# A change to a kernel

A Trainium2 kernel in raw Bass. Each change is traced through the code before it is run; then its result is given, and at the end why.

## The inputs

From the reference program:

~~~python
D_MODEL = 1024
BATCH = 1
SEQ = 2048
DEPTH = 1
MIX_WIDTH = D_MODEL
ATT_WIDTH = MIX_WIDTH // 2
CONV_WIDTH = MIX_WIDTH - ATT_WIDTH
ATT_HEADS = 4
ATT_DH = ATT_WIDTH // (2 * ATT_HEADS)
ATT_VH = 2 * ATT_DH
CONV_GROUPS = 8
CONV_K = 3
D_FF = ((8 * D_MODEL // 3 + 255) // 256) * 256
N_BUCKETS = 32
MAX_DISTANCE = 128
Q_BLOCK = 128
EPS = 1e-6
IN_WIDTH = 3 * ATT_WIDTH + 3 * CONV_WIDTH
kernel_name = 'hybrid_diffattn_shortconv_encoder'
_drawn_inputs = setup_inputs
def setup_inputs(seed: int = 0) -> dict:
    key = jax.random.key(seed)
    ks = jax.random.split(key, 20)
    f32 = jnp.float32
    nrm = lambda k, shape, scale: jax.random.normal(k, shape, f32) * scale
    return {
        'x': jax.random.normal(ks[0], (BATCH, SEQ, D_MODEL), f32),
        'norm_mix_g': 1.0 + nrm(ks[1], (DEPTH, D_MODEL), 0.02),
        'w_in': nrm(ks[2], (DEPTH, D_MODEL, IN_WIDTH), D_MODEL ** -0.5),
        'lambda_q1': nrm(ks[3], (DEPTH, ATT_DH), 0.1),
        'lambda_k1': nrm(ks[4], (DEPTH, ATT_DH), 0.1),
        'lambda_q2': nrm(ks[5], (DEPTH, ATT_DH), 0.1),
        'lambda_k2': nrm(ks[6], (DEPTH, ATT_DH), 0.1),
        'subln_g': 1.0 + nrm(ks[7], (DEPTH, ATT_VH), 0.02),
        'rel_bias': nrm(ks[8], (N_BUCKETS, ATT_HEADS), 0.5),
        'conv_w': nrm(ks[9], (DEPTH, CONV_K, CONV_WIDTH), CONV_K ** -0.5),
        'w_out': nrm(ks[10], (DEPTH, MIX_WIDTH, D_MODEL), MIX_WIDTH ** -0.5),
        'norm_ffn_g': 1.0 + nrm(ks[11], (DEPTH, D_MODEL), 0.02),
        'w_gate': nrm(ks[12], (DEPTH, D_MODEL, D_FF), D_MODEL ** -0.5),
        'w_up': nrm(ks[13], (DEPTH, D_MODEL, D_FF), D_MODEL ** -0.5),
        'w_down': nrm(ks[14], (DEPTH, D_FF, D_MODEL), D_FF ** -0.5),
        'final_g': 1.0 + nrm(ks[15], (D_MODEL,), 0.02),
    }
def setup_inputs(seed=0):
    import zlib
    import numpy as np
    out = dict(_drawn_inputs(seed))
    spreads = {}
    factors = {'lambda_q1': 4.691,
     'lambda_k1': 3.414,
     'lambda_q2': 8.0,
     'subln_g': 5.848,
     'norm_ffn_g': 4.87,
     'final_g': 2.859}
    for name, (base, spread) in spreads.items():
        noise = np.random.default_rng([zlib.crc32(name.encode()), seed]).standard_normal(out[name].shape)
        drawn = base * np.exp(spread * noise) if base else spread * noise
        out[name] = __import__('jax').numpy.asarray(drawn.astype(out[name].dtype))
    for name, factor in factors.items():
        out[name] = (out[name] * factor).astype(out[name].dtype)
    return out
~~~

## The kernel

This version passes the check below. Parts that the changes do not touch are left out, as marked.

~~~python
from contextlib import ExitStack
import concourse.bass as bass
from concourse import mybir
from concourse.alu_op_type import AluOpType as ALU
FP32 = mybir.dt.float32
F32R = mybir.dt.float32r
ACT = mybir.ActivationFunctionType
AXIS = mybir.AxisListType
P = 128
BANK = 512
SEQ, D = 2048, 1024
HEADS, DH = 4, 64
D_FF = 2816
EPS = 1e-6
LAM_INIT = 0.2
KT = D // P
# ... lines 17 to 21 left out
F_CHUNKS = D_FF // P
# ... lines 23 to 27 left out
def build(nc, x, norm_mix_g, w_in, lambda_q1, lambda_k1, lambda_q2, lambda_k2, subln_g, rel_bias, conv_w,
# ... lines 29 to 36 left out
    with ExitStack() as kept:
        def sem(name):
            return kept.enter_context(nc.semaphore(name))
        def keep(name, shape, dt=FP32):
            return kept.enter_context(nc.sbuf_tensor(name, shape, dt))
        identity = keep("identity", [P, P])
# ... lines 43 to 68 left out
        projected = front.enter_context(nc.psum_tensor("projected", [P, 4 * BANK], FP32))
        u_turned = front.enter_context(nc.psum_tensor("u_turned", [P, 2, KT, P], FP32))
# ... lines 71 to 118 left out
        scores = mid.enter_context(nc.psum_tensor("scores", [P, 2, HALF], FP32))
        tile_turned = mid.enter_context(nc.psum_tensor("tile_turned", [P, 2, 4, P], FP32))
        o_sum = mid.enter_context(nc.psum_tensor("o_sum", [P, BANK], FP32))
        o_norm = mid.enter_context(nc.psum_tensor("o_norm", [P, BANK], FP32))
# ... lines 123 to 173 left out
        def at(offset, name, shape, dt=FP32):
            return nc.alloc_sbuf_tensor_at(name, shape, dt, offset=origin + offset)
        SLOT = 16384
        tail = 7 * SLOT
        z_slot = [[at(SLOT * k + 8192 * n, f"z_{'hi' if n == 0 else 'lo'}_{k}", [P, 4, BANK], F32R) for n in range(2)] for k in range(7)]
        o_part = [at(3 * SLOT + 32768 * n, f"o_part_{'hi' if n == 0 else 'lo'}", [P, KT, D], F32R) for n in range(2)]
        o_raw = at(0, "o_raw", [P, KT, D])
        m_part = [at(tail + 8192 * n, f"m_part_{'hi' if n == 0 else 'lo'}", [P, 2, KT, P], F32R) for n in range(2)]
# ... lines 182 to 203 stand in the diff
        out_gain = at(4 * SLOT, "out_gain", [P, D])
        sink = at(5 * SLOT, "sink", [P, 4, D])
        row_sumsq = at(tail + 94208, "row_sumsq", [P, 16])
        row_mean = at(tail + 94272, "row_mean", [P, 16])
        row_rstd = at(tail + 94336, "row_rstd", [P, 16])
        y_sumsq = at(tail + 94400, "y_sumsq", [P, 16])
        y_mean = at(tail + 94464, "y_mean", [P, 16])
        y_rstd = at(tail + 94528, "y_rstd", [P, 16])
        banks = back_psum.enter_context(nc.psum_tensor("banks", [P, 8, BANK], FP32))
        back_psum.close()
        o_sums = [banks[:, 2 * n:2 * n + 2].rearrange("p b n -> p (b n)") for n in range(2)]
        z_turned = [banks[:, 4 + 2 * n:6 + 2 * n].rearrange("p b (k q) -> p (b k) q", q=P) for n in range(2)]
        c_bank = [banks[:, b] for b in (0, 1, 4, 5)]
        BANK_OF = (0, 1, 0, 2, 3, 2, 3)
        y_banks = [banks[:, b:b + 2].rearrange("p b n -> p (b n)") for b in (2, 6, 0, 4)]
        rows_dram = nc.dram_tensor("rows_x", (SEQ, D), FP32, kind="Internal").ap()
        z_dram = nc.dram_tensor("z_blocks", (2, 7, 4, P, BANK), FP32, kind="Internal").ap()
        hid_dram = nc.dram_tensor("hidden_t", (F_CHUNKS, P, SEQ), FP32, kind="Internal").ap()
        ORDER = [8 * half + i + 4 * b for half in range(2) for i in range(4) for b in range(2)]
        N_ROWS = len(ORDER)
        STEPS = 2 * F_CHUNKS
        mid_done = sem("mid_done")
        o_loaded = [sem(f"o_loaded_{i}") for i in range(KT)]
        m_loaded = [sem(f"m_loaded_{i}") for i in range(2)]
        rows_loaded = [sem(f"rows_loaded_{i}") for i in range(2)]
        rows_stored = [sem(f"rows_stored_{i}") for i in range(2)]
        ffn_gain_loaded, out_gain_loaded = sem("ffn_gain_loaded"), sem("out_gain_loaded")
        o_hi_ready, o_lo_ready, m_hi_ready, m_lo_ready = map(sem, ("o_hi_ready", "o_lo_ready", "m_hi_ready", "m_lo_ready"))
        o_summed, rows_added, row_sumsq_ready, row_mean_ready, row_rstd_ready = map(
            sem, ("o_summed", "rows_added", "row_sumsq_ready", "row_mean_ready", "row_rstd_ready"))
        z_ready, z_turned_ready, zt_ready, zt_sum_ready = map(sem, ("z_ready", "z_turned_ready", "zt_ready", "zt_sum_ready"))
# ... lines 235 to 241 stand in the diff
        hid_loaded = [sem(f"hid_loaded_{i}") for i in range(2)]
        down_loaded = [sem(f"down_loaded_{i}") for i in range(2)]
        y_rows_loaded = [sem(f"y_rows_loaded_{i}") for i in range(8)]
        f_hi_ready, f_lo_ready, y_ready, y_added = map(sem, ("f_hi_ready", "f_lo_ready", "y_ready", "y_added"))
        y_sumsq_ready, y_mean_ready, y_rstd_ready, out_ready = map(sem, ("y_sumsq_ready", "y_mean_ready", "y_rstd_ready", "out_ready"))
# ... lines 247 to 250 left out
        def _(sp):
# ... lines 252 to 254 left out
            def load_x(sb, j):
                sp.wait_ge(u_ready, 4 * sb + j + 1)
                rows = x_rows[sb * BANK + j * P:sb * BANK + (j + 1) * P, :] if isinstance(sb, int) else x_rows[bass.ds(sb * BANK + j * P, P), :]
# ... lines 258 to 326 left out
            def load_q(h, b):
                sp.wait_ge(q_ready, 4 * h + b + 1)
                for half in range(2):
                    src = qkv_dram[bass.ds(h + b // 4, 1), :, (b % 4) * BANK:(b % 4 + 1) * BANK]
                    sp.dma_start(q_stage[half * DH:(half + 1) * DH], src.rearrange("o (c r) s -> r (o c) s", c=2)).then_inc(q_loaded, 16)
            def load_k(h, j):
                sp.wait_ge(k_ready, 4 * h + j + 1)
                for half in range(2):
                    src = qkv_dram[bass.ds(h + HEADS, 1), :, j * BANK:(j + 1) * BANK]
# ... lines 336 to 382 left out
            def load_rows(n):
                i = ORDER[n]
                if n >= 2:
                    sp.wait_ge(rows_stored[n % 2], 16 * (n // 2))
                    sp.wait_ge(z_ready, n - 1)
                sp.dma_start(rows[:, n % 2], x_rows[i * P:(i + 1) * P, :]).then_inc(rows_loaded[n % 2], 16)
            def store_rows(n):
                i = ORDER[n]
                sp.wait_ge(rows_added, n + 1)
                sp.dma_start(rows_dram[i * P:(i + 1) * P, :], rows[:, n % 2]).then_inc(rows_stored[n % 2], 16)
            def store_z(pair):
                half, column = pair // 4, pair % 4 * P
# ... lines 395 to 402 stand in the diff
            load_m(1)
            for kt in range(1, KT):
                sp.dma_start(o_raw[:, kt], w_out[0, kt * P:(kt + 1) * P, :]).then_inc(o_loaded[kt], 16)
# ... lines 406 to 424 stand in the diff
                if n in (10, 11, 12, 13):
                    if n == 10:
                        sp.wait_ge(z_stored[0], 16 * 28)
                    else:
                        sp.wait_ge(z_lo_ready, n - 10)
                    sp.dma_start(z_stage[0][:, :, :], z_dram[0, n - 10].rearrange("k p t -> p k t")).then_inc(z_loaded[0], 16)
            def store_hid(half, step, chunk, b):
# ... lines 432 to 472 stand in the diff
                    if group >= 2:
                        sp.wait_ge(out_stored[slot], 16)
                    sp.dma_start(y_rows[:, slot], rows_dram[i * P:(i + 1) * P, :]).then_inc(y_rows_loaded[slot], 16)
            def load_down(group, chunk, slot, wait=True):
                if wait:
                    sp.wait_ge(f_lo_ready, 2 * (F_CHUNKS * group + chunk) - 2)
                sp.dma_start(hid_raw[:, slot], hid_dram[bass.ds(chunk, 1), :, group * BANK:(group + 1) * BANK].rearrange("o p t -> p (o t)")
                             ).then_inc(hid_loaded[slot], 16)
# ... lines 481 to 486 stand in the diff
            store_hid(1, STEPS - 1, F_CHUNKS - 1, 1)
            sp.wait_ge(product_ready, 7 * STEPS)
            load_y_rows(0)
            sp.dma_start(out_gain[:, :], final_g[0:1, :].to_broadcast([P, D])).then_inc(out_gain_loaded, 16)
            with sp.Fori(1, F_CHUNKS // 2) as pair:
                load_down(0, 2 * pair, 0)
                load_down(0, 2 * pair + 1, 1)
            for group in range(1, 4):
                if group == 2:
                    sp.wait_ge(hid_stored[0], 16 + 16 * STEPS)
# ... lines 497 to 506 left out
        def _(pool):
# ... lines 508 to 531 left out
            with pool.Fori(0, HEADS - 1) as h:
                for t in LATER:
                    attention_step(h, t)
            for t in LATER:
                attention_step(HEADS - 1, t)
            pool.sem_inc(mid_done, 1)
# ... lines 538 to 574 stand in the diff
                    pool.wait_ge(y_mean_ready, n + 1)
                    nc.gpsimd.tensor_tensor(y_rstd[:, n:n + 1], y_mean[:, n:n + 1], neg_half[:, 0:1], ALU.pow).then_inc(y_rstd_ready, 1)
                for j in range(4):
                    n = 4 * group + j
# ... lines 579 to 581 left out
        def _(act):
# ... lines 583 to 588 left out
            def square(sb, j):
                act.wait_ge(x_loaded[j % 2], 32 * sb + 16 * (j // 2) + 16)
                nc.scalar.activation(conv_y[:, (j % 2) * D:(j % 2 + 1) * D], x_tile[:, j % 2], ACT.Square,
                                     accum_out=sumsq[:, j:j + 1]).then_inc(sumsq_ready, 1)
# ... lines 593 to 676 left out
            def exponential(h, t, part):
                rows = exp_0[:, t % 4] if part == 0 else exp_1[:, t % 2]
                act.wait_ge(neg_max_ready, 32 * h + 2 * t + part + 1)
                nc.scalar.activation(rows, rows, ACT.Exp, bias=neg_max[:, t % 2, part:part + 1],
                                     accum_out=exp_sum[:, part, t % 16:t % 16 + 1]).then_inc(exp_ready, 1)
# ... lines 682 to 741 left out
            def split_m(n):
                act.wait_ge(m_loaded[n % 2], 32 * (n // 2) + 32)
                if n >= 2:
                    act.wait_ge(o_summed, n - 1)
                nc.scalar.activation(m_part[0][:, n % 2], m_raw[:, n % 2], ACT.Copy).then_inc(m_hi_ready, 1)
            def split_o(kt):
                act.wait_ge(o_loaded[kt], 16)
# ... lines 749 to 757 stand in the diff
                if pair and n % 2 == 0:
                    act.wait_ge(z_stored[(pair - 1) // 4], 16 * 7 * ((pair - 1) % 4 + 1))
                nc.scalar.activation(zt[:, n % 2], z_turned[n % 2], ACT.Copy).then_inc(zt_ready, 1)
            def split_z(half, k, stage, loads):
                act.wait_ge(z_loaded[stage], 16 * loads)
# ... lines 763 to 774 stand in the diff
            def copy_p_0(step):
                act.wait_ge(product_ready, 7 * step + 1)
                nc.scalar.activation(p_0[:, :], c_bank[0], ACT.Copy).then_inc(p_0_ready, 1)
            def silu_first(step):
                act.wait_ge(product_ready, 7 * step + 3)
                act.wait_ge(hid_ready, 2 * step - 1 + 2)
                nc.scalar.activation(silu_0[:, :], c_bank[0], ACT.Silu).then_inc(silu_0_ready, 1)
# ... lines 782 to 793 stand in the diff
            split_m(0)
            for kt in range(KT):
                split_o(kt)
            split_m(1)
            for n in range(N_ROWS):
                square_rows(n)
                if n + 2 < N_ROWS:
# ... lines 801 to 831 stand in the diff
                if parts_used:
                    act.wait_ge(y_ready, 4 * n - 4)
                nc.scalar.activation(hid_part[slot][0][:, :], hid_raw[:, slot], ACT.Copy).then_inc(f_hi_ready, 1)
                act.wait_ge(down_loaded[slot], 8 * F_CHUNKS * group + 8 * (chunk - slot) + 16)
                nc.scalar.activation(down_part[slot][0][:, :], down_raw[:, slot], ACT.Copy).then_inc(f_hi_ready, 1)
            def square_y(group, j):
                n = 4 * group + j
                act.wait_ge(y_added, n + 1)
                nc.scalar.activation(sink[:, j], y_rows[:, n % 8], ACT.Square, accum_out=y_sumsq[:, n:n + 1]).then_inc(y_sumsq_ready, 1)
            copy_p_0(STEPS - 1)
# ... lines 842 to 858 left out
        def _(dve):
# ... lines 860 to 992 left out
            def attention_step(h, t):
# ... lines 994 to 1000 left out
                for what in DVE_ORDER[t % 4].split():
# ... lines 1002 to 1007 left out
                    if what == "r" and exists(h, t, -1):
                        tb, slot = (t - 1) % 16, (t - 1) % 2
# ... lines 1010 to 1050 left out
            def split_m(n):
                dve.wait_ge(m_hi_ready, n + 1)
                nc.vector.tensor_tensor(m_part[1][:, n % 2], m_raw[:, n % 2], m_part[0][:, n % 2].bitcast(FP32),
                                        ALU.subtract).then_inc(m_lo_ready, 1)
            def split_o(kt):
                dve.wait_ge(o_hi_ready, kt + 1)
                nc.vector.tensor_tensor(o_part[1][:, kt], o_raw[:, kt], o_part[0][:, kt].bitcast(FP32),
                                        ALU.subtract).then_inc(o_lo_ready, 1)
            def add_rows(n):
                dve.wait_ge(o_summed, n + 1)
                dve.wait_ge(rows_loaded[n % 2], 16 * (n // 2) + 16)
                nc.vector.tensor_tensor(rows[:, n % 2], o_sums[n % 2], rows[:, n % 2], ALU.add).then_inc(rows_added, 1)
            def norm_rows(n):
# ... lines 1064 to 1077 stand in the diff
                dve.wait_ge(product_ready, 7 * step + product + 1)
                dve.wait_ge(combined, 5 * step + after + 5)
                nc.vector.tensor_tensor(out_tile[:, :], c_bank[bank], addend[:, :], ALU.add).then_inc(combined, 1)
            def make_u_2(step):
                dve.wait_ge(hid_ready, 2 + 2 * step)
                dve.wait_ge(p_0_ready, step + 1)
                combine(step, u_2, 1, 1, p_0, 0)
            def make_u_3(step):
                combine(step, u_3, 3, 2, u_2, U2)
            def make_c_22(step):
                combine(step, up_1, 4, 3, u_3, U3)
            def make_c_21(step):
                combine(step, up_0, 5, 2, u_2, U2)
            def make_c_12(step):
                combine(step, u_2, 6, 3, u_2, U2)
            def hidden(step, b):
                if b == 0:
                    dve.wait_ge(silu_0_ready, step + 1)
                    dve.wait_ge(combined, 5 * step + C21 + 5)
                else:
# ... lines 1098 to 1104 stand in the diff
                    if k == 3:
                        make_u_3(step)
                    if k == 4:
                        make_c_22(step)
                    if k == 5:
                        make_c_21(step)
# ... lines 1111 to 1120 stand in the diff
                split_o(kt)
            split_m(1)
            for n in range(N_ROWS):
                add_rows(n)
                if n + 2 < N_ROWS:
                    split_m(n + 2)
# ... lines 1127 to 1164 stand in the diff
                nc.vector.tensor_tensor(hid_part[slot][1][:, :], hid_raw[:, slot], hid_part[slot][0][:, :].bitcast(FP32),
                                        ALU.subtract).then_inc(f_lo_ready, 1)
                dve.wait_ge(f_hi_ready, 2 * n + 2)
                nc.vector.tensor_tensor(down_part[slot][1][:, :], down_raw[:, slot], down_part[slot][0][:, :].bitcast(FP32),
                                        ALU.subtract).then_inc(f_lo_ready, 1)
            def add_y(group, j):
                n = 4 * group + j
                dve.wait_ge(y_ready, 4 * F_CHUNKS * group + 4 * (F_CHUNKS - 1) + j + 1)
                dve.wait_ge(y_rows_loaded[n % 8], 16 * (group // 2) + 16)
                nc.vector.tensor_tensor(y_rows[:, n % 8], y_banks[j], y_rows[:, n % 8], ALU.add).then_inc(y_added, 1)
            def mean_y(group, j):
                n = 4 * group + j
                dve.wait_ge(y_sumsq_ready, n + 1)
                nc.vector.tensor_scalar(y_mean[:, n:n + 1], y_sumsq[:, n:n + 1], 1.0 / D, EPS, ALU.mult, ALU.add).then_inc(y_mean_ready, 1)
            def norm_y(group, j):
                n = 4 * group + j
# ... lines 1181 to 1187 stand in the diff
            for group in range(4):
                for chunk in range(2, 6):
                    split_down(group, chunk, chunk % 2)
                    if group:
                        mean_y(group - 1, chunk - 2)
                        norm_y(group - 1, chunk - 2)
                with dve.Fori(3, F_CHUNKS // 2) as pair:
                    split_down(group, 2 * pair, 0)
                    split_down(group, 2 * pair + 1, 1)
# ... lines 1197 to 1206 left out
        def _(pe):
# ... lines 1208 to 1213 left out
            def product(bank, r, rows):
                for kt in range(KT):
                    for n, (w, u) in enumerate(((0, 0), (0, 1), (1, 0))):
                        last = nc.tensor.matmul(projected[:, bank * BANK:(bank + 1) * BANK], w_part[w][:, r, kt],
# ... lines 1218 to 1220 left out
            def turn_u(sb, j):
                pe.wait_ge(u_ready, 2 + 4 * sb + j + 1)
                pe.wait_ge(u_lo_ready, 4 * sb + j + 1)
                for kt in range(KT):
                    last = nc.tensor.transpose(u_turned[:, j % 2, kt], u_tile[:, j % 2, kt * P:(kt + 1) * P],
# ... lines 1226 to 1270 left out
            def turn_group(h, t, index):
# ... lines 1272 to 1277 left out
                for i in range(4):
# ... lines 1279 to 1282 left out
                    last = nc.tensor.transpose(turned_bank(h, t, index)[:, i], src, identity[:, :])
                last.then_inc(group_turned, 1)
            def value_part(h, t, e):
                for kt in range(2 * e, 2 * e + 2):
                    for n, (v, a) in enumerate(((0, 0), (0, 1), (1, 0))):
                        last = nc.tensor.matmul(o_sum[:, :], v_part[v][:, kt], a_t[a][:, kt],
# ... lines 1289 to 1299 left out
            def attention_step(h, t):
                groups = len(step_groups(h, t))
                for what in PE_ORDER[t % 4].split():
# ... lines 1303 to 1313 left out
                    if what == "M" and exists(h, t, -8):
                        pe.wait_ge(o_sq_ready, 4 * h + t // 4 - 1)
                        for j in range(4):
                            last = nc.tensor.matmul(o_norm[:, j:j + 1], o_sq[:, j * P:(j + 1) * P], mean_col[:, :], start=True, stop=True)
                        last.then_inc(o_mean_ready, 1)
                    if what == "R" and exists(h, t, -10):
                        pe.wait_ge(head_rstd_ready, 4 * h + t // 4 - 1)
                        for j in range(4):
                            last = nc.tensor.matmul(o_norm[:, j * P:(j + 1) * P], head_rstd[:, j:j + 1].to_broadcast([P, P]), identity[:, :],
# ... lines 1323 to 1338 left out
            def project_tile(n):
# ... lines 1340 to 1342 left out
                for kt in range(KT):
                    if n == 0:
                        pe.wait_ge(o_lo_ready, kt + 1)
                    for t, (m, w) in enumerate(((0, 0), (0, 1), (1, 0))):
                        for b in range(2):
                            last = nc.tensor.matmul(o_sums[n % 2][:, b * BANK:(b + 1) * BANK], m_part[m][:, n % 2, kt],
                                                    o_part[w][:, kt, b * BANK:(b + 1) * BANK], start=(kt == 0 and t == 0),
                                                    stop=(kt == KT - 1 and t == 2))
                last.then_inc(o_summed, 1)
            def turn_z(n):
                pe.wait_ge(z_ready, n + 1)
# ... lines 1354 to 1360 stand in the diff
                if fresh is not None:
                    pe.wait_ge(z_lo_ready, 7 * fresh + k + 1)
                if k == 0:
                    pe.wait_ge(silu_0_ready, step)
# ... lines 1365 to 1376 left out
                for kt in range(4):
                    for t, (w, z) in enumerate(((0, 0), (0, 1), (1, 0))):
                        last = nc.tensor.matmul(c_bank[BANK_OF[k]], w_slot[k][w][:, kt], z_slot[k][z][:, kt],
# ... lines 1380 to 1382 left out
            def first_product(k):
# ... lines 1384 to 1391 left out
                for kt in range(4):
                    for t, (w, z) in enumerate(((0, 0), (0, 1), (1, 0))):
                        last = nc.tensor.matmul(c_bank[BANK_OF[k]], w_slot[k][w][:, kt], z_slot[k][z][:, kt],
                                                start=(kt == 0 and t == 0 and k in (0, 1, 3, 4)), stop=(kt == 3 and t == 2),
                                                skip_group_check=True)
                last.then_inc(product_ready, 1)
            for n in range(N_ROWS):
# ... lines 1399 to 1410 stand in the diff
                for k in range(7):
                    block_product(step, k)
            for k in range(7):
                block_product(F_CHUNKS, k, 1)
            with pe.Fori(F_CHUNKS + 1, STEPS) as step:
                for k in range(7):
                    block_product(step, k)
            def down_chunk(group, chunk, slot, fresh=False, final=False):
                n = F_CHUNKS * group + chunk
                pe.wait_ge(f_lo_ready, 2 * n + 2)
                for j in range(4):
# ... lines 1422 to 1425 left out
                    for t, (h, w) in enumerate(((0, 0), (0, 1), (1, 0))):
                        for c in range(2):
                            last = nc.tensor.matmul(y_banks[j][:, c * BANK:(c + 1) * BANK], hid_part[slot][h][:, j * P:(j + 1) * P],
# ... lines 1429 to 1465 left out
~~~

## The check

Each version is built for the chip and then run in the instruction-level simulator with its race detector on. The run must end, and the outputs must be finite and agree with the reference within bounds. A version can fail by a data race, a semaphore race, a deadlock, NaN or inf, wrong values, a read of memory that it has not written, or a refusal by the build. The simulator fills memory that was never written with NaN and refuses most reads of bytes that still belong to an earlier tile.

## Change 1, to the kernel above

~~~diff
--- before.py
+++ after.py
@@ -182,22 +182,24 @@
         m_raw = at(tail + 16384, "m_raw", [P, 2, KT, P])
         ffn_gain = at(tail + 24576, "ffn_gain", [P, D])
         rows = at(tail + 28672, "rows", [P, 2, D])
-        z_tile = at(tail + 36864, "z_tile", [P, 2, D])
-        zt = at(tail + 45056, "zt", [P, 2, KT, P])
-        zt_sum = at(tail + 53248, "zt_sum", [P, 4, 4, P])
-        w_slot = [[at(tail + 4096 * k + 2048 * n, f"w_{'hi' if n == 0 else 'lo'}_{k}", [P, 4, P], F32R) for n in range(2)] for k in range(7)]
-        z_stage = [at(tail + 77824, "z_stage_0", [P, 4, BANK]), at(tail + 28672, "z_stage_1", [P, 4, BANK])]
+        z_tile = at(tail + 36864, "z_tile", [P, D])
+        zt = at(tail + 40960, "zt", [P, 2, KT, P])
+        zt_sum = at(tail + 49152, "zt_sum", [P, 4, 4, P])
+        w_at = [81920 + 4096 * k for k in range(3)] + [4096 * k for k in range(4)]
+        w_slot = [[at(tail + w_at[k] + 2048 * n, f"w_{'hi' if n == 0 else 'lo'}_{k}", [P, 4, P], F32R) for n in range(2)] for k in range(7)]
+        z_stage = [at(tail + 73728, "z_stage_0", [P, 4, BANK]), at(tail + 28672, "z_stage_1", [P, 4, BANK])]
+        p_0 = at(tail + 16384, "p_0", [P, BANK])
+        u_2 = at(tail + 18432, "u_2", [P, BANK])
+        u_3 = at(tail + 20480, "u_3", [P, BANK])
+        up_1 = at(tail + 22528, "up_1", [P, BANK])
+        up_0 = at(tail + 40960, "up_0", [P, BANK])
+        silu_0 = at(tail + 43008, "silu_0", [P, BANK])
         hid_stage = at(tail + 45056, "hid_stage", [P, 2, BANK])
-        u_3 = at(tail + 36864, "u_3", [P, BANK])
-        up_0 = at(tail + 38912, "up_0", [P, BANK])
-        up_1 = at(tail + 40960, "up_1", [P, BANK])
-        silu_0 = at(tail + 43008, "silu_0", [P, BANK])
-        gu_raw = at(tail + 61440, "gate_up_raw", [P, 2, KT, P])
-        w_sum = at(tail + 69632, "w_sum", [P, 4, 4, P])
-        p_0 = at(tail + 86016, "p_0", [P, BANK])
-        u_2 = at(tail + 88064, "u_2", [P, BANK])
-        down_raw = at(tail + 53248, "down_raw", [P, 2, D])
-        hid_raw = at(tail + 90112, "hid_raw", [P, 2, BANK])
+        g_raw = [at(tail + 57344, "gate_raw_0", [P, KT, P]), at(tail + 24576, "gate_raw_1", [P, KT, P])]
+        up_raw = [at(tail + 61440, "up_raw_0", [P, KT, P]), at(tail + 36864, "up_raw_1", [P, KT, P])]
+        w_sum = at(tail + 65536, "w_sum", [P, 4, 4, P])
+        down_raw = at(tail + 49152, "down_raw", [P, 2, D])
+        hid_raw = at(tail + 28672, "hid_raw", [P, 2, BANK])
         hid_part = [[at(SLOT * s + 2048 * n, f"hid_{'hi' if n == 0 else 'lo'}_{s}", [P, BANK], F32R) for n in range(2)] for s in range(2)]
         down_part = [[at(SLOT * s + 4096 + 4096 * n, f"down_{'hi' if n == 0 else 'lo'}_{s}", [P, D], F32R) for n in range(2)] for s in range(2)]
         y_rows = at(2 * SLOT, "y_rows", [P, 8, D])
@@ -235,7 +237,9 @@
         z_stored = [sem(f"z_stored_{i}") for i in range(2)]
         z_loaded = [sem(f"z_loaded_{i}") for i in range(2)]
         z_hi_ready, z_lo_ready = sem("z_hi_ready"), sem("z_lo_ready")
-        gu_loaded, w_sum_ready, w_hi_ready_2, w_lo_ready_2 = map(sem, ("gate_up_loaded", "w_sum_ready", "gate_up_hi_ready", "gate_up_lo_ready"))
+        z_placed = [sem(f"z_placed_{k}") for k in (4, 5, 6)]
+        gu_loaded = [sem(f"gate_up_loaded_{i}") for i in range(2)]
+        w_sum_ready, w_hi_ready_2, w_lo_ready_2 = map(sem, ("w_sum_ready", "gate_up_hi_ready", "gate_up_lo_ready"))
         product_ready, p_0_ready, combined, silu_0_ready, silu_1_ready, hid_ready = map(
             sem, ("product_ready", "p_0_ready", "combined", "silu_0_ready", "silu_1_ready", "hid_ready"))
         hid_stored = [sem(f"hid_stored_{i}") for i in range(2)]
@@ -395,8 +399,8 @@
                 sp.wait_ge(zt_ready, 2 * pair + 2)
                 for k, src in ((0, zt[:, 0, 0:4]), (2, zt[:, 0, 4:8]), (6, zt[:, 1, 4:8])):
                     sp.dma_start(z_dram[half, k, :, :, column:column + P].rearrange("k p t -> p k t"), src).then_inc(z_stored[half], 16)
-                for n, k in ((0, 4), (1, 1), (2, 3), (3, 5)):
-                    sp.wait_ge(zt_sum_ready, 4 * pair + n + 1)
+                for done, (n, k) in enumerate(((0, 4), (2, 3), (1, 1), (3, 5))):
+                    sp.wait_ge(zt_sum_ready, 4 * pair + done + 1)
                     sp.dma_start(z_dram[half, k, :, :, column:column + P].rearrange("k p t -> p k t"), zt_sum[:, n]).then_inc(z_stored[half], 16)
             load_m(0)
             sp.dma_start(o_raw[:, 0], w_out[0, 0:P, :]).then_inc(o_loaded[0], 16)
@@ -406,19 +410,21 @@
             load_rows(0)
             load_rows(1)
             sp.dma_start(ffn_gain[:, :], norm_ffn_g[0:1, :].to_broadcast([P, D])).then_inc(ffn_gain_loaded, 16)
-            def load_gate_up(step, chunk):
-                sp.wait_ge(w_lo_ready_2, 7 * step)
-                for n, w in enumerate((w_gate, w_up)):
-                    sp.dma_start(gu_raw[:, n], w[0].rearrange("(kt p) n -> p kt n", p=P)[:, :, bass.ds(chunk * P, P)]
-                                 ).then_inc(gu_loaded, 16)
+            def load_gate_up(chunk, slot):
+                for raw, w in ((g_raw, w_gate), (up_raw, w_up)):
+                    sp.dma_start(raw[slot][:, :, :], w[0].rearrange("(kt p) n -> p kt n", p=P)[:, :, bass.ds(chunk * P, P)]
+                                 ).then_inc(gu_loaded[slot], 16)
             for n in range(N_ROWS):
                 if n + 2 < N_ROWS:
                     load_m(n + 2)
                 if n == 2:
-                    for g, w in enumerate((w_gate, w_up)):
-                        sp.dma_start(gu_raw[:, g], w[0].rearrange("(kt p) n -> p kt n", p=P)[:, :, 0:P]).then_inc(gu_loaded, 16)
+                    load_gate_up(0, 0)
                 if n % 2 == 0 and n >= 2:
                     store_z(n // 2 - 1)
+                if n == N_ROWS - 1:
+                    sp.wait_ge(o_summed, N_ROWS)
+                    for k in (4, 5, 6):
+                        sp.dma_start(z_slot[k][1][:, :, :].bitcast(FP32), z_dram[0, k].rearrange("k p t -> p k t")).then_inc(z_placed[k - 4], 16)
                 store_rows(n)
                 if n + 2 < N_ROWS:
                     load_rows(n + 2)
@@ -432,41 +438,41 @@
                 sp.wait_ge(hid_ready, 2 + 2 * step + b + 1)
                 sp.dma_start(hid_dram[bass.ds(chunk, 1), :, half * HALF + b * BANK:half * HALF + (b + 1) * BANK].rearrange("o p t -> p (o t)"),
                              hid_stage[:, b]).then_inc(hid_stored[b], 16)
-            def load_z_late(k):
-                sp.wait_ge(z_lo_ready, k - 1)
-                if k == 4:
-                    sp.wait_ge(z_ready, N_ROWS)
-                    sp.wait_ge(rows_stored[0], 16 * (N_ROWS // 2))
-                    sp.wait_ge(rows_stored[1], 16 * (N_ROWS // 2))
-                sp.dma_start(z_stage[(k + 1) % 2][:, :, :], z_dram[0, k].rearrange("k p t -> p k t")).then_inc(z_loaded[(k + 1) % 2], 16)
             def load_z_next(k):
                 sp.wait_ge(z_lo_ready, 7 + k - 1)
                 sp.wait_ge(z_stored[1], 16 * 28)
+                sp.wait_ge(rows_stored[k % 2], 16 * (N_ROWS // 2))
                 sp.dma_start(z_stage[k % 2][:, :, :], z_dram[1, k].rearrange("k p t -> p k t")).then_inc(z_loaded[k % 2], 16)
-            load_z_late(4)
+            def gate_up_step(half, step, chunk, slot, next_chunk=None):
+                if next_chunk is not None:
+                    sp.wait_ge(w_lo_ready_2, 7 * step + 7)
+                    load_gate_up(next_chunk, slot)
+                store_hid(half, step, chunk, 0)
+                store_hid(half, step, chunk, 1)
+            sp.wait_ge(z_ready, N_ROWS)
+            sp.wait_ge(z_turned_ready, N_ROWS)
+            load_gate_up(1, 1)
             store_z(N_ROWS // 2 - 1)
-            load_z_late(5)
-            load_z_late(6)
+            gate_up_step(0, 0, 0, 0, 2)
+            with sp.Fori(0, F_CHUNKS // 2 - 2) as pair:
+                gate_up_step(0, 2 * pair + 1, 2 * pair + 1, 1, 2 * pair + 3)
+                gate_up_step(0, 2 * pair + 2, 2 * pair + 2, 0, 2 * pair + 4)
+            gate_up_step(0, F_CHUNKS - 3, F_CHUNKS - 3, 1, F_CHUNKS - 1)
+            load_z_next(0)
+            gate_up_step(0, F_CHUNKS - 2, F_CHUNKS - 2, 0, 0)
+            load_z_next(1)
+            sp.wait_ge(w_lo_ready_2, 7 * F_CHUNKS)
             load_gate_up(1, 1)
-            store_hid(0, 0, 0, 0)
-            store_hid(0, 0, 0, 1)
-            with sp.Fori(1, F_CHUNKS - 1) as chunk:
-                load_gate_up(chunk + 1, chunk + 1)
-                store_hid(0, chunk, chunk, 0)
-                store_hid(0, chunk, chunk, 1)
-            load_z_next(0)
-            load_z_next(1)
-            load_gate_up(F_CHUNKS, 0)
             for k in range(2, 5):
                 load_z_next(k)
             store_hid(0, F_CHUNKS - 1, F_CHUNKS - 1, 0)
             load_z_next(5)
             load_z_next(6)
             store_hid(0, F_CHUNKS - 1, F_CHUNKS - 1, 1)
-            with sp.Fori(0, F_CHUNKS - 1) as chunk:
-                load_gate_up(chunk + F_CHUNKS + 1, chunk + 1)
-                store_hid(1, chunk + F_CHUNKS, chunk, 0)
-                store_hid(1, chunk + F_CHUNKS, chunk, 1)
+            with sp.Fori(0, F_CHUNKS // 2 - 1) as pair:
+                gate_up_step(1, 2 * pair + F_CHUNKS, 2 * pair, 0, 2 * pair + 2)
+                gate_up_step(1, 2 * pair + 1 + F_CHUNKS, 2 * pair + 1, 1, 2 * pair + 3)
+            gate_up_step(1, STEPS - 2, F_CHUNKS - 2, 0)
             def load_y_rows(group):
                 for j in range(4):
                     slot, i = group % 2 * 4 + j, 4 * group + j
@@ -481,6 +487,7 @@
                 sp.dma_start(down_raw[:, slot], w_down[0, bass.ds(chunk * P, P), :]).then_inc(down_loaded[slot], 16)
             sp.wait_ge(hid_stored[0], 16 + 16 * F_CHUNKS)
             sp.wait_ge(hid_stored[1], 16 + 16 * F_CHUNKS)
+            sp.wait_ge(z_lo_ready, 14)
             load_down(0, 0, 0, False)
             load_down(0, 1, 1, False)
             store_hid(1, STEPS - 1, F_CHUNKS - 1, 0)
@@ -538,37 +545,8 @@
             def rsqrt_row(n):
                 pool.wait_ge(row_mean_ready, n + 1)
                 nc.gpsimd.tensor_tensor(row_rstd[:, n:n + 1], row_mean[:, n:n + 1], neg_half[:, 0:1], ALU.pow).then_inc(row_rstd_ready, 1)
-            def sum_z(pair):
-                pool.wait_ge(zt_ready, 2 * pair + 2)
-                if pair:
-                    pool.wait_ge(z_stored[(pair - 1) // 4], 16 * 7 * ((pair - 1) % 4 + 1))
-                b11, b21, b12, b22 = zt[:, 0, 0:4], zt[:, 0, 4:8], zt[:, 1, 0:4], zt[:, 1, 4:8]
-                t1, t2, t3, t4 = (zt_sum[:, n] for n in range(4))
-                nc.gpsimd.tensor_tensor(t1, b12, b11, ALU.subtract).then_inc(zt_sum_ready, 1)
-                pool.wait_ge(zt_sum_ready, 4 * pair + 1)
-                nc.gpsimd.tensor_tensor(t2, b22, t1, ALU.subtract).then_inc(zt_sum_ready, 1)
-                nc.gpsimd.tensor_tensor(t3, b22, b12, ALU.subtract).then_inc(zt_sum_ready, 1)
-                pool.wait_ge(zt_sum_ready, 4 * pair + 2)
-                nc.gpsimd.tensor_tensor(t4, b21, t2, ALU.subtract).then_inc(zt_sum_ready, 1)
-            def sum_weights(step):
-                pool.wait_ge(gu_loaded, 32 * step + 32)
-                a11, a12, a21, a22 = gu_raw[:, 0, 0:4], gu_raw[:, 0, 4:8], gu_raw[:, 1, 0:4], gu_raw[:, 1, 4:8]
-                s1, s2, s3, s4 = (w_sum[:, n] for n in range(4))
-                nc.gpsimd.tensor_tensor(s1, a21, a22, ALU.add).then_inc(w_sum_ready, 1)
-                pool.wait_ge(w_sum_ready, 4 * step + 1)
-                nc.gpsimd.tensor_tensor(s2, s1, a11, ALU.subtract).then_inc(w_sum_ready, 1)
-                nc.gpsimd.tensor_tensor(s3, a11, a21, ALU.subtract).then_inc(w_sum_ready, 1)
-                pool.wait_ge(w_sum_ready, 4 * step + 2)
-                nc.gpsimd.tensor_tensor(s4, a12, s2, ALU.subtract).then_inc(w_sum_ready, 1)
             for n in range(N_ROWS):
                 rsqrt_row(n)
-                if n % 2 == 0 and n >= 2:
-                    sum_z(n // 2 - 1)
-                if n == 4:
-                    sum_weights(0)
-            sum_z(N_ROWS // 2 - 1)
-            with pool.Fori(1, STEPS) as step:
-                sum_weights(step)
             for group in range(4):
                 for j in range(4):
                     n = 4 * group + j
@@ -749,9 +727,9 @@
                 nc.scalar.activation(o_part[0][:, kt], o_raw[:, kt], ACT.Copy).then_inc(o_hi_ready, 1)
             def square_rows(n):
                 act.wait_ge(rows_added, n + 1)
-                if n >= 2:
-                    act.wait_ge(z_turned_ready, n - 1)
-                nc.scalar.activation(z_tile[:, n % 2], rows[:, n % 2], ACT.Square, accum_out=row_sumsq[:, n:n + 1]).then_inc(row_sumsq_ready, 1)
+                if n:
+                    act.wait_ge(z_turned_ready, n)
+                nc.scalar.activation(z_tile[:, :], rows[:, n % 2], ACT.Square, accum_out=row_sumsq[:, n:n + 1]).then_inc(row_sumsq_ready, 1)
             def evacuate_z(n):
                 act.wait_ge(z_turned_ready, n + 1)
                 pair = n // 2
@@ -763,12 +741,15 @@
                 if half:
                     act.wait_ge(product_ready, 7 * (F_CHUNKS - 1) + k + 1)
                 nc.scalar.activation(z_slot[k][0][:, :, :], z_stage[stage][:, :, :], ACT.Copy).then_inc(z_hi_ready, 1)
-            def split_w(step, k, first=False):
+            def split_placed_z(k):
+                act.wait_ge(z_placed[k - 4], 16)
+                nc.scalar.activation(z_slot[k][0][:, :, :], z_slot[k][1][:, :, :].bitcast(FP32), ACT.Copy).then_inc(z_hi_ready, 1)
+            def split_w(step, slot, k, first=False):
                 if not first:
                     act.wait_ge(product_ready, 7 * step - 7 + k + 1)
-                src, n_sum = ((gu_raw[:, 0, 0:4], 0), (w_sum[:, 1], 2), (gu_raw[:, 0, 4:8], 0), (w_sum[:, 2], 3), (w_sum[:, 0], 1),
-                              (gu_raw[:, 1, 4:8], 0), (w_sum[:, 3], 4))[k]
-                act.wait_ge(gu_loaded, 32 * step + 32)
+                src, n_sum = ((g_raw[slot][:, 0:4], 0), (w_sum[:, 1], 2), (g_raw[slot][:, 4:8], 0), (w_sum[:, 2], 3), (w_sum[:, 0], 1),
+                              (up_raw[slot][:, 4:8], 0), (w_sum[:, 3], 4))[k]
+                act.wait_ge(gu_loaded[slot], 16 * (step - slot) + 32)
                 if n_sum:
                     act.wait_ge(w_sum_ready, 4 * step + n_sum)
                 nc.scalar.activation(w_slot[k][0][:, :, :], src, ACT.Copy).then_inc(w_hi_ready_2, 1)
@@ -782,12 +763,12 @@
             def silu_second(step):
                 act.wait_ge(combined, 5 * step + C12 + 5)
                 nc.scalar.activation(u_2[:, :], u_2[:, :], ACT.Silu).then_inc(silu_1_ready, 1)
-            def gate_up_step(step, later=None):
+            def gate_up_step(step, slot, later=None):
                 copy_p_0(step)
                 for k in range(7):
                     if k == 2:
                         silu_first(step)
-                    split_w(step + 1, k)
+                    split_w(step + 1, 1 - slot, k)
                     if later:
                         later(k)
                 silu_second(step)
@@ -801,31 +782,35 @@
                     split_m(n + 2)
                 if n >= 1:
                     evacuate_z(n - 1)
+                if n == 6:
+                    for k in range(3):
+                        split_w(0, 0, k, True)
                 if n in (11, 12, 13):
                     split_z(0, n - 11, 0, n - 10)
             act.wait_ge(o_summed, N_ROWS)
-            for k in range(3):
-                split_w(0, k, True)
             split_z(0, 3, 0, 4)
-            split_w(0, 3, True)
+            split_w(0, 0, 3, True)
             copy_p_0(0)
+            for k in range(4, 7):
+                split_w(0, 0, k, True)
             evacuate_z(N_ROWS - 1)
-            split_z(0, 4, 1, 1)
-            split_w(0, 4, True)
-            split_z(0, 5, 0, 5)
-            split_w(0, 5, True)
-            act.wait_ge(z_ready, N_ROWS)
-            split_w(0, 6, True)
-            split_z(0, 6, 1, 2)
+            split_placed_z(4)
             silu_first(0)
-            for k in range(7):
-                split_w(1, k)
+            split_placed_z(5)
+            split_w(1, 1, 0)
+            split_w(1, 1, 1)
+            split_placed_z(6)
+            for k in range(2, 7):
+                split_w(1, 1, k)
             silu_second(0)
-            with act.Fori(1, F_CHUNKS - 1) as step:
-                gate_up_step(step)
-            gate_up_step(F_CHUNKS - 1, lambda k: split_z(1, k, k % 2, (6 if k % 2 == 0 else 3) + k // 2))
-            with act.Fori(F_CHUNKS, STEPS - 1) as step:
-                gate_up_step(step)
+            with act.Fori(0, F_CHUNKS // 2 - 1) as pair:
+                gate_up_step(2 * pair + 1, 1)
+                gate_up_step(2 * pair + 2, 0)
+            gate_up_step(F_CHUNKS - 1, 1, lambda k: split_z(1, k, k % 2, (5 if k % 2 == 0 else 1) + k // 2))
+            with act.Fori(F_CHUNKS // 2, F_CHUNKS - 1) as pair:
+                gate_up_step(2 * pair, 0)
+                gate_up_step(2 * pair + 1, 1)
+            gate_up_step(STEPS - 2, 0)
             def split_down(group, chunk, slot, parts_used=True):
                 n = F_CHUNKS * group + chunk
                 act.wait_ge(hid_loaded[slot], 8 * F_CHUNKS * group + 8 * (chunk - slot) + 16)
@@ -1064,14 +1049,43 @@
                 dve.wait_ge(row_sumsq_ready, n + 1)
                 nc.vector.tensor_scalar(row_mean[:, n:n + 1], row_sumsq[:, n:n + 1], 1.0 / D, EPS, ALU.mult, ALU.add).then_inc(row_mean_ready, 1)
                 dve.wait_ge(row_rstd_ready, n + 1)
-                nc.vector.scalar_tensor_tensor(z_tile[:, n % 2], rows[:, n % 2], row_rstd[:, n:n + 1], ffn_gain[:, :],
+                nc.vector.scalar_tensor_tensor(z_tile[:, :], rows[:, n % 2], row_rstd[:, n:n + 1], ffn_gain[:, :],
                                                ALU.mult, ALU.mult).then_inc(z_ready, 1)
             def split_z(half, k, stage):
                 dve.wait_ge(z_hi_ready, 7 * half + k + 1)
                 nc.vector.tensor_tensor(z_slot[k][1][:, :, :], z_stage[stage][:, :, :], z_slot[k][0][:, :, :].bitcast(FP32),
                                         ALU.subtract).then_inc(z_lo_ready, 1)
-            def split_w(step, k):
-                src = (gu_raw[:, 0, 0:4], w_sum[:, 1], gu_raw[:, 0, 4:8], w_sum[:, 2], w_sum[:, 0], gu_raw[:, 1, 4:8], w_sum[:, 3])[k]
+            def split_placed_z(k):
+                dve.wait_ge(z_hi_ready, k + 1)
+                raw = z_slot[k][1][:, :, :]
+                nc.vector.tensor_tensor(raw, raw.bitcast(FP32), z_slot[k][0][:, :, :].bitcast(FP32), ALU.subtract).then_inc(z_lo_ready, 1)
+            def sum_z(pair):
+                dve.wait_ge(zt_ready, 2 * pair + 2)
+                if pair:
+                    dve.wait_ge(z_stored[(pair - 1) // 4], 16 * 7 * ((pair - 1) % 4 + 1))
+                b11, b21, b12, b22 = zt[:, 0, 0:4], zt[:, 0, 4:8], zt[:, 1, 0:4], zt[:, 1, 4:8]
+                t1, t2, t3, t4 = (zt_sum[:, n] for n in range(4))
+                nc.vector.tensor_tensor(t1, b12, b11, ALU.subtract).then_inc(zt_sum_ready, 1)
+                nc.vector.tensor_tensor(t3, b22, b12, ALU.subtract).then_inc(zt_sum_ready, 1)
+                dve.wait_ge(zt_sum_ready, 4 * pair + 1)
+                nc.vector.tensor_tensor(t2, b22, t1, ALU.subtract).then_inc(zt_sum_ready, 1)
+                dve.wait_ge(zt_sum_ready, 4 * pair + 3)
+                nc.vector.tensor_tensor(t4, b21, t2, ALU.subtract).then_inc(zt_sum_ready, 1)
+            def sum_weights(step, slot, n):
+                a11, a12, a21, a22 = g_raw[slot][:, 0:4], g_raw[slot][:, 4:8], up_raw[slot][:, 0:4], up_raw[slot][:, 4:8]
+                s1, s2, s3, s4 = (w_sum[:, i] for i in range(4))
+                if n == 0:
+                    dve.wait_ge(gu_loaded[slot], 16 * (step - slot) + 32)
+                    dve.wait_ge(w_lo_ready_2, 7 * step)
+                    nc.vector.tensor_tensor(s1, a21, a22, ALU.add).then_inc(w_sum_ready, 1)
+                    dve.wait_ge(w_sum_ready, 4 * step + 1)
+                    nc.vector.tensor_tensor(s2, s1, a11, ALU.subtract).then_inc(w_sum_ready, 1)
+                else:
+                    nc.vector.tensor_tensor(s3, a11, a21, ALU.subtract).then_inc(w_sum_ready, 1)
+                    dve.wait_ge(w_sum_ready, 4 * step + 2)
+                    nc.vector.tensor_tensor(s4, a12, s2, ALU.subtract).then_inc(w_sum_ready, 1)
+            def split_w(step, slot, k):
+                src = (g_raw[slot][:, 0:4], w_sum[:, 1], g_raw[slot][:, 4:8], w_sum[:, 2], w_sum[:, 0], up_raw[slot][:, 4:8], w_sum[:, 3])[k]
                 dve.wait_ge(w_hi_ready_2, 7 * step + k + 1)
                 nc.vector.tensor_tensor(w_slot[k][1][:, :, :], src, w_slot[k][0][:, :, :].bitcast(FP32), ALU.subtract).then_inc(w_lo_ready_2, 1)
             def combine(step, out_tile, product, bank, addend, after):
@@ -1098,7 +1112,7 @@
                     dve.wait_ge(silu_1_ready, step + 1)
                 dve.wait_ge(hid_stored[b], 16 * step + 16)
                 nc.vector.tensor_tensor(hid_stage[:, b], (up_0, up_1)[b][:, :], (silu_0, u_2)[b][:, :], ALU.mult).then_inc(hid_ready, 1)
-            def gate_up_step(step, later=None, split=True):
+            def gate_up_step(step, slot, later=None, next_sums=True):
                 for k in range(7):
                     if k == 1:
                         make_u_2(step)
@@ -1111,10 +1125,13 @@
                         hidden(step, 0)
                     if k == 6:
                         make_c_12(step)
-                    if split:
-                        split_w(step + 1, k)
+                    split_w(step + 1, 1 - slot, k)
+                    if k == 1:
+                        sum_weights(step + 1, 1 - slot, 1)
                     if later:
                         later(k)
+                if next_sums:
+                    sum_weights(step + 2, slot, 0)
                 hidden(step, 1)
             split_m(0)
             for kt in range(KT):
@@ -1127,38 +1144,50 @@
                 if n == 0:
                     dve.wait_ge(ffn_gain_loaded, 16)
                 norm_rows(n)
+                if n % 2 == 0 and n >= 2:
+                    sum_z(n // 2 - 1)
+                if n == 4:
+                    sum_weights(0, 0, 0)
+                    sum_weights(0, 0, 1)
+                if n == 6:
+                    for k in range(3):
+                        split_w(0, 0, k)
                 if n in (11, 12, 13):
                     split_z(0, n - 11, 0)
-            for k in range(3):
-                split_w(0, k)
             split_z(0, 3, 0)
-            split_w(0, 3)
+            split_w(0, 0, 3)
             make_u_2(0)
-            split_z(0, 4, 1)
-            split_w(0, 4)
+            for k in range(4, 7):
+                split_w(0, 0, k)
+            split_placed_z(4)
+            sum_z(N_ROWS // 2 - 1)
             make_u_3(0)
-            split_z(0, 5, 0)
-            split_w(0, 5)
+            split_placed_z(5)
+            sum_weights(1, 1, 0)
+            split_w(1, 1, 0)
             make_c_22(0)
-            split_w(0, 6)
-            split_z(0, 6, 1)
-            split_w(1, 0)
-            split_w(1, 1)
+            split_w(1, 1, 1)
+            split_placed_z(6)
+            sum_weights(1, 1, 1)
+            split_w(1, 1, 2)
+            dve.wait_ge(z_stored[1], 16 * 28)
             make_c_21(0)
-            dve.wait_ge(z_stored[1], 16 * 28)
+            split_w(1, 1, 3)
             hidden(0, 0)
-            split_w(1, 2)
-            split_w(1, 3)
-            split_w(1, 4)
+            split_w(1, 1, 4)
             make_c_12(0)
-            split_w(1, 5)
-            split_w(1, 6)
+            split_w(1, 1, 5)
+            split_w(1, 1, 6)
+            sum_weights(2, 0, 0)
             hidden(0, 1)
-            with dve.Fori(1, F_CHUNKS - 1) as step:
-                gate_up_step(step)
-            gate_up_step(F_CHUNKS - 1, lambda k: split_z(1, k, k % 2))
-            with dve.Fori(F_CHUNKS, STEPS - 1) as step:
-                gate_up_step(step)
+            with dve.Fori(0, F_CHUNKS // 2 - 1) as pair:
+                gate_up_step(2 * pair + 1, 1)
+                gate_up_step(2 * pair + 2, 0)
+            gate_up_step(F_CHUNKS - 1, 1, lambda k: split_z(1, k, k % 2))
+            with dve.Fori(F_CHUNKS // 2, F_CHUNKS - 1) as pair:
+                gate_up_step(2 * pair, 0)
+                gate_up_step(2 * pair + 1, 1)
+            gate_up_step(STEPS - 2, 0, next_sums=False)
             def split_down(group, chunk, slot):
                 n = F_CHUNKS * group + chunk
                 dve.wait_ge(f_hi_ready, 2 * n + 1)
@@ -1181,7 +1210,13 @@
                 dve.wait_ge(y_rstd_ready, n + 1)
                 nc.vector.scalar_tensor_tensor(y_rows[:, n % 8], y_rows[:, n % 8], y_rstd[:, n:n + 1], out_gain[:, :],
                                                ALU.mult, ALU.mult).then_inc(out_ready, 1)
-            gate_up_step(STEPS - 1, split=False)
+            make_u_2(STEPS - 1)
+            make_u_3(STEPS - 1)
+            make_c_22(STEPS - 1)
+            make_c_21(STEPS - 1)
+            hidden(STEPS - 1, 0)
+            make_c_12(STEPS - 1)
+            hidden(STEPS - 1, 1)
             split_down(0, 0, 0)
             split_down(0, 1, 1)
             dve.wait_ge(out_gain_loaded, 16)
@@ -1354,7 +1389,7 @@
                 if n >= 2:
                     pe.wait_ge(zt_ready, n - 1)
                 for kt in range(KT):
-                    last = nc.tensor.transpose(z_turned[n % 2][:, kt], z_tile[:, n % 2, kt * P:(kt + 1) * P], identity[:, :])
+                    last = nc.tensor.transpose(z_turned[n % 2][:, kt], z_tile[:, kt * P:(kt + 1) * P], identity[:, :])
                 last.then_inc(z_turned_ready, 1)
             def block_product(step, k, fresh=None):
                 pe.wait_ge(w_lo_ready_2, 7 * step + k + 1)
@@ -1399,12 +1434,12 @@
                 project_tile(n)
                 if n >= 1:
                     turn_z(n - 1)
-            pe.wait_ge(rows_added, N_ROWS)
+            pe.wait_ge(rows_added, N_ROWS - 1)
             first_product(0)
             first_product(1)
             turn_z(N_ROWS - 1)
             first_product(2)
-            pe.wait_ge(zt_ready, N_ROWS)
+            pe.wait_ge(zt_ready, N_ROWS - 1)
             for k in range(3, 7):
                 first_product(k)
             with pe.Fori(1, F_CHUNKS) as step:
~~~

### Trace

1. The diff in order.
 - Layout: `z_tile` becomes one buffer at tail+36864. `zt` moves to 40960..49152 and `zt_sum` to 49152..57344. `w_slot` 3..6 go onto `m_part`, and 0..2 to 81920..94208. `p_0`, `u_2`, `u_3`, `up_1` go onto `m_raw`; `up_0` (40960) and `silu_0` (43008) are set, and `hid_stage` stays at 45056. Gate and up raws get two slots.
 - Semaphores: `z_placed` x3, and `gu_loaded` x2.
 - SP: `zt_sum` store order, `load_gate_up` by slot, placed z loads at n = 15, loops by pairs.
 - Pool: `sum_z` and `sum_weights` removed.
 - ACT: one-buffer `square_rows`, `split_placed_z`, slots in `split_w`, a new order after the row loop.
 - DVE: takes `sum_z` and `sum_weights`, new order, unrolled last step.
 - PE: one-buffer `turn_z`, lower waits before `first_product`.

2. Space: the last new end is 90112 + 4096 = 94208, where `row_sumsq` starts. The old end was the same: `hid_raw` at 90112 + 4096. No growth.

3. One `z_tile`. ACT writes it as the Square output at row n behind `act.wait_ge(z_turned_ready, n)`, so `turn_z(n-1)` has read it. DVE rewrites it behind `row_sumsq_ready, n + 1`; PE reads behind `z_ready, n + 1`. For n = 1: `z_turned_ready` 1 comes from `turn_z(0)` after `project_tile(1)`, whose m part is split ahead of the row loop. That circle is open at n = 15 as well.

4. `sum_z` on DVE increments for t1, t3, t2, t4. SP stores (0,4), (2,3), (1,1), (3,5) at counts 1, 2, 3, 4, the same order. t2 waits for t1 with `4 * pair + 1`; t4 waits for t2 with `4 * pair + 3`. Pair 0 runs at DVE n = 2, needing `zt_ready` 2 from `evacuate_z(1)` at ACT n = 2. `evacuate_z(2)` waits `z_stored[0]` 112, and that needs the four sums, so zt reuse between pairs is ordered. Matches.

5. `sum_weights`: step 0 waits 32 on `gu_loaded[0]`, step 1 waits 32 on `[1]`, step 2 waits 64 on `[0]`. Two DMAs of 16 per load agree. s1 to s4 count 1 to 4, as the `n_sum` table of `split_w` expects. The slot is reloaded behind `w_lo_ready_2, 7 * step + 7`; the last `split_w` of a step follows all four sums on DVE, so every reader is done. For step 22, slot 0 is loaded in `gate_up_step(0, 20, 20, 0, 0)` after 147; for step 23, slot 1 after 154. Both counts are reached without the loaded data.

6. Early weight splits. `w_slot` 0..2 at ACT n = 6 lie in bytes no row-phase buffer uses. `w_slot` 3 lies on `m_part` and comes after `act.wait_ge(o_summed, N_ROWS)`, so PE has finished with it. `p_0` lies on `m_raw`, whose last DVE reader, `split_m(15)`, precedes `o_summed` 16 through `m_lo_ready`.

7. Placed z: SP waits `o_summed` 16, then fills `z_slot[4..6][1]`, which lie on `o_part`. `z_dram[0]` was complete at n = 10 through `z_stored[0]` 448. ACT waits `z_placed`, DVE waits `z_hi_ready` 5, 6, 7, and the in-place subtract keeps the same address per element. Nothing wrong there.

8. PE waits: `rows_added` 15 frees banks 0 and 1, which belong to `o_sums[0]`, last used by row 14. `zt_ready` 15 frees banks 4 and 5, `z_turned[0]`, last used by row 14. The even rows make both lower numbers correct.

9. New overlays on `zt`. `zt[:, 0]` covers 40960..45056, its half 4:8 being 43008..45056. `silu_0` is exactly that half. For pair 7, `evacuate_z(14)` writes it; its readers are the store `(2, zt[:, 0, 4:8])` of `store_z(7)` and `b21` in `nc.vector.tensor_tensor(t4, b21, t2, ALU.subtract)` of `sum_z(7)`. `hid_stage` and `up_0` are written by DVE after `dve.wait_ge(z_stored[1], 16 * 28)`, so those two are covered. Who covers `silu_0`, which ACT writes?

10. ACT's order after the row loop is `split_z(0, 3, 0, 4)`, `split_w` 3, `copy_p_0(0)`, `split_w` 4..6, `evacuate_z(15)`, `split_placed_z(4)`, `silu_first(0)`. The waits of `silu_first(0)` are `product_ready` 3 and `hid_ready` 2*0-1+2 = 1.
 - ACT's last `z_stored` wait is in `evacuate_z(14)`: `z_stored[1]`, 16*7*3 = 336, which covers pairs 4 to 6 only.
 - `split_placed_z(4)` waits only on `z_placed[0]`, filled by SP before `store_z(7)`.
 - `hid_ready`: DVE's `make_u_2(0)` already needs 2 and stands ahead of `sum_z(7)`, so the value 1 is reached without those sums.
 - `product_ready` 3 comes from `first_product(2)`. Its own wait lines are left out. On the printed lines it comes before product 3, and it needs blocks 0..2, split earlier, and `turn_z(15)`; none of these follows pair 7's readers. In the older layout `silu_0` lay on `z_tile`, which `turn_z(15)` does protect; that protection does not reach `zt`.

11. The timing. DVE runs `split_placed_z(4)` after `z_hi_ready` 5, which ACT raises just before `silu_first(0)`. So while DVE works through that 2048-element subtract and then t1, t3, t2, ACT can already write 512 elements into `silu_0`; t4 then reads `b21` overwritten by silu values. On the other path, SP issues `store_z(7)` after `zt_ready` 16 and two gate loads. The Trainium skill's DMA page says only the full semaphore count shows that a DMA has finished, and ACT waits for none. Its overview page says engines are ordered only by semaphores. Both pairs of accesses stay unordered, ACT write against DVE read and ACT write against DMA read. This corrects any reading of step 4 that would extend its order past pair 7: there the next writer is not `evacuate_z`.

12. Remaining places. `load_z_next` waits `rows_stored` 128 on both stages, and counts 5 + k//2 and 1 + k//2 match four and zero earlier loads. `load_gate_up(1, 1)` waits `z_ready` 16 and `z_turned_ready` 16, which free `ffn_gain` and `z_tile`. `hid_raw` waits `z_lo_ready` 14, after the last `z_stage_1` reader. `down_raw` lies on `zt_sum`, stored long before. No cycle was found in the paired loops.

13. Forecast: the run should report a data race at step 0 of the feed-forward part, between `silu_first(0)` writing `silu_0` and the readers of `zt[:, 0, 4:8]` of pair 7. It does not depend on timing for a detector that goes by ordering. Wrong values for block products 2 and 5 of the second half would be the consequence, met later. The only doubt is the left-out waits of `first_product`.

Verdict before the run: it fails with a data race (chance of passing: 6 in 100).

### Result

The version failed with a data race.

~~~text
RaceCondition: Single-core race (core 0)
READ(zt_72) without proper synchronization with prior op WRITE(silu_0_95) which is Activation instruction #689, but this READ is only synchronized with Activation instructions through #688.
Prior Instruction I-3075 : ACT Activation wait:S[hid_ready]>=1 out=[dt.float32@silu_0_95_set:[[512, 128], [1, 512]]] in=[dt.float32@banks_set:[[4096, 128], [1, 512]], 0, 1, 0] func=ActivationFunctionType.Silu  update:S[silu_0_ready]++1
Current Instruction I-5793 : DVE TensorTensor wait:S[zt_sum_ready]>=31 out=[dt.float32@zt_sum_73_set+1536:[[2048, 128], [1, 512]]] in=[dt.float32@zt_72_set+512:[[2048, 128], [1, 512]], dt.float32@zt_sum_73_set+512:[[2048, 128], [1, 512]]] op=AluOpType.subtract  update:S[zt_sum_ready]++1
~~~

## Trying a fix

Steps 9 to 11 found this fault: `silu_0_95` is `silu_first(0)`'s output, and the read of `zt_72` at `zt_sum_ready` 31 is `sum_z(7)`'s t4. ACT lacks a completion wait; `z_stored[1]` 448 covers both t4 and the DMA read, whereas `zt_sum_ready` 32 leaves the DMA uncovered.

~~~diff
--- before.py
+++ after.py
@@ -796,4 +796,5 @@
             evacuate_z(N_ROWS - 1)
             split_placed_z(4)
+            act.wait_ge(z_stored[1], 16 * 28)
             silu_first(0)
             split_placed_z(5)
~~~

The last store of `store_z(7)` waits for `zt_sum_ready` 32, so count 448 follows t4 and all seven stores. The new risk is a cycle, but `evacuate_z(15)` and `split_placed_z(4)` stand ahead of the wait on ACT, and `sum_z(7)` stands ahead of `make_u_3(0)` on DVE. No bytes or increments change. A later overlay hidden by this race remains the main doubt. Chance of passing: 88 in 100.

The patched version passed the check.

The run confirms that the added wait closes both orders, t4 and the DMA read, with no cycle; it ran on the simulator, not on a chip. The patch cures the fault: 448 is the full count of `z_stored[1]`. It keeps the whole change, and gives up the overlap of `silu_first(0)` and the ACT work after it with `sum_z(7)` and all of `store_z(7)`, of which two accesses read these bytes.

## Why change 1 failed

The rule is in the skill's overview page: engines are ordered only by semaphores, and unsynchronized access is a real hazard. Before the change `silu_0` lay on `z_tile`, whose last reader there, `turn_z(N_ROWS - 1)`, is issued before `first_product(2)`; ACT's product wait covered it. On a chip, ACT may overwrite `b21` before t4 reads it, giving wrong sums (not run).

The trace in hindsight. Steps 9 to 11 decided it, and they hold: step 9 found the overlay, step 10 showed that none of ACT's waits covers pair 7, and step 11 named t4 reading `b21`, the pair in the message. Step 10 rested partly on the left-out wait lines of `first_product`; the message settles that doubt, since it gives the write as the prior op, so no wait held it behind the read. The second unordered reader, the DMA of `store_z(7)`, is not named by the message; the patched version orders it by the same wait, and no run tested it alone. The wrong values of step 13 were not run either.

To carry over. When a re-layout makes a scratch tile share another buffer's bytes, whichever of the two moved, list that buffer's last readers, DMA stores included, and check that the first new write is ordered after each, by a wait on its own engine or through a chain of waits that reaches it. A wait held by another engine covers the write only where the writing engine waits, directly or through others, for something that follows that wait.
